# A change to a kernel

A Trainium2 kernel in Tile. Each change is traced through the code before it is run; then its result is given, and at the end why.

## The inputs

From the reference program:

~~~python
D_MODEL = 1024
BATCH = 1
SEQ = 512
DEPTH = 1
GRID_W = 64
CTX_LEN = 256
NA_HEADS = 8
NA_HEAD_DIM = 64
NA_WIN_ROWS = 8
NA_WIN_COLS = 16
GDN_HEADS = 4
GDN_HEAD_DIM = 128
GDN_CONV = 5
GDN_CHUNK = 64
D_FF = 2816
N_MOD = 9
ROPE_THETA = 10000.0
LN_EPS = 1e-6
NORM_EPS = 1e-6
DEEPNORM_ALPHA = (2 * DEPTH) ** 0.25
DEEPNORM_BETA = (8 * DEPTH) ** -0.25
NA_W = NA_HEADS * NA_HEAD_DIM
GDN_W = GDN_HEADS * GDN_HEAD_DIM
IN_SIZES = (NA_W, NA_W, NA_W, 3 * GDN_W, GDN_W, 2 * GDN_HEADS, 2 * GDN_HEADS, D_MODEL, D_MODEL)
kernel_name = 'hybrid_natten_gdn_macaron_dit_layer'
_drawn_inputs = setup_inputs
def setup_inputs(seed: int = 0) -> dict:
    key = jax.random.key(seed)
    ks = jax.random.split(key, 22)
    f32 = jnp.float32
    def nrm(k, shape, scale=1.0):
        return jax.random.normal(k, shape, f32) * scale
    n_in = sum(IN_SIZES)
    dt = jnp.exp(jax.random.uniform(ks[14], (DEPTH, 2, GDN_HEADS), f32, math.log(1e-3), math.log(1e-1)))
    return {
        'x': nrm(ks[0], (BATCH, SEQ, D_MODEL)),
        'c': nrm(ks[1], (BATCH, D_MODEL)),
        'ctx': nrm(ks[2], (BATCH, CTX_LEN, D_MODEL)),
        'c_ctx': nrm(ks[3], (D_MODEL,)),
        'w_ada': nrm(ks[4], (DEPTH, D_MODEL, N_MOD * D_MODEL), 0.5 * D_MODEL ** -0.5),
        'b_ada': nrm(ks[5], (DEPTH, N_MOD * D_MODEL), 0.02),
        'ln_g': 1.0 + nrm(ks[6], (DEPTH, 3, D_MODEL), 0.02),
        'ln_b': nrm(ks[7], (DEPTH, 3, D_MODEL), 0.02),
        'ffn1_w_in': nrm(ks[8], (DEPTH, D_MODEL, 2 * D_FF), D_MODEL ** -0.5),
        'ffn1_w_out': nrm(ks[9], (DEPTH, D_FF, D_MODEL), DEEPNORM_BETA * D_FF ** -0.5),
        'w_in': nrm(ks[10], (DEPTH, D_MODEL, n_in), D_MODEL ** -0.5),
        'na_rpb': nrm(ks[11], (DEPTH, NA_HEADS, 2 * NA_WIN_ROWS - 1, 2 * NA_WIN_COLS - 1), 0.1),
        'gdn_conv_w': nrm(ks[12], (DEPTH, GDN_CONV, 3 * GDN_W), GDN_CONV ** -0.5),
        'gdn_a_log': jnp.log(jax.random.uniform(ks[13], (DEPTH, 2, GDN_HEADS), f32, 1.0, 16.0)),
        'gdn_dt_bias': dt + jnp.log(-jnp.expm1(-dt)),
        'gdn_norm_w': 1.0 + nrm(ks[15], (DEPTH, GDN_HEAD_DIM), 0.02),
        'w_pa': nrm(ks[16], (DEPTH, NA_W, D_MODEL), NA_W ** -0.5),
        'w_pb': nrm(ks[17], (DEPTH, GDN_W, D_MODEL), GDN_W ** -0.5),
        'w_o': nrm(ks[18], (DEPTH, D_MODEL, D_MODEL), DEEPNORM_BETA * D_MODEL ** -0.5),
        'ffn2_w_in': nrm(ks[19], (DEPTH, D_MODEL, 2 * D_FF), D_MODEL ** -0.5),
        'ffn2_w_out': nrm(ks[20], (DEPTH, D_FF, D_MODEL), DEEPNORM_BETA * D_FF ** -0.5),
    }
def setup_inputs(seed=0):
    import zlib
    import numpy as np
    out = dict(_drawn_inputs(seed))
    spreads = {}
    factors = {'ctx': 5.743,
     'c_ctx': 3.452,
     'b_ada': 7.221,
     'na_rpb': 8.0,
     'gdn_a_log': 5.941,
     'gdn_dt_bias': 3.325,
     'gdn_norm_w': 8.0}
    for name, (base, spread) in spreads.items():
        noise = np.random.default_rng([zlib.crc32(name.encode()), seed]).standard_normal(out[name].shape)
        drawn = base * np.exp(spread * noise) if base else spread * noise
        out[name] = __import__('jax').numpy.asarray(drawn.astype(out[name].dtype))
    for name, factor in factors.items():
        out[name] = (out[name] * factor).astype(out[name].dtype)
    return out
~~~

## The kernel

This version passes the check below. Parts that the changes do not touch are left out, as marked.

~~~python
from contextlib import nullcontext
import math
from contextlib import ExitStack
import numpy as np
import concourse.bass as bass
import concourse.tile as tile
from concourse import mybir
F32 = mybir.dt.float32
F32R = mybir.dt.float32r
AF = mybir.ActivationFunctionType
ALU = mybir.AluOpType
AX = mybir.AxisListType.X
PSUM = bass.MemoryType.PSUM
DRAM = bass.MemoryType.DRAM
P = 128
D = 1024
KT = D // P
NX = 512
NCT = 256
# ... lines 20 to 36 left out
def _win_index():
    tiles, idx = [], {}
    for name, n in (("k", 4), ("v", 4), ("q", 4), ("va", 4), ("ka", 4), ("qa", 4), ("z", 4), ("ga", 8), ("gb", 8)):
        for m in range(n):
            idx[(name, m)] = len(tiles)
            tiles.append(SEC[name] + m * P)
    return tiles, idx
WIN_COLS, WIN_IDX = _win_index()
def body(ctx, tc, I, out, dbg=None):
    nc = tc.nc
    V, S, G, T = nc.vector, nc.scalar, nc.gpsimd, nc.tensor
# ... lines 48 to 59 left out
    def tl(p, shape, tag, bufs=1, dt=F32):
        uid[0] += 1
        return p.tile(list(shape), dt, name=f"{tag}_{uid[0]}", tag=tag, bufs=bufs)
# ... lines 63 to 67 left out
    dp, close_dp = pool("dp", space=DRAM)
# ... lines 69 to 76 left out
    bcol = tl(cp, [P, 72], "bcol")
    colx = tl(cp, [P, 72], "colx")
    colc = tl(cp, [P, 72], "colc")
    marks = {}
    def rsqrt_eps(sp, src, n, scale=None, eng=G):
        ve = tl(sp, [P, n], f"ve{n}", 4)
        if scale is None:
            marks["ve"] = eng.tensor_scalar(ve[:], src, EPS, None, op0=ALU.add).ins
        else:
            G.tensor_scalar(ve[:], src, scale, EPS, op0=ALU.mult, op1=ALU.add)
        rs = tl(sp, [P, n], f"rs{n}", 4)
        G.tensor_tensor(rs[:], ve[:], mhalf[:, 0:n], ALU.pow)
        return rs
    def ln_stats(sp, src):
        st = tl(sp, [P, 2, 6], "bst", 4)
        V.bn_stats(st[:, 0, :], src[:, 0:512])
        V.bn_stats(st[:, 1, :], src[:, 512:1024])
        mv = tl(sp, [P, 2], "bmv", 4)
        V.bn_aggr(mv[:], st[:])
        return mv, rsqrt_eps(sp, mv[:, 1:2], 1, eng=V)
    def ln_norm(sp, dst, src, act=False, eng=V):
        mv, rs = ln_stats(sp, src)
        if act:
            nb = tl(sp, [P, 1], "nb", 4)
            marks["nb"] = V.tensor_scalar(nb[:], mv[:, 0:1], rs[:, 0:1], -1.0, op0=ALU.mult, op1=ALU.mult).ins
            marks["y"] = S.activation(dst, src[:], AF.Identity, bias=nb[:, 0:1], scale=rs[:, 0:1]).ins
        else:
            eng.tensor_scalar(dst, src[:], mv[:, 0:1], rs[:, 0:1], op0=ALU.subtract, op1=ALU.mult)
    def split(src, hi, lo, behind=()):
        with tc.issue_after(behind[0]) if behind and behind[0] else nullcontext():
            S.copy(hi, src)
        with tc.issue_after(behind[1]) if behind else nullcontext():
            marks["lo"] = V.tensor_tensor(lo, src, hi.bitcast(F32), ALU.subtract).ins
    def to_u(tp, pp, xn, uh, ul, c0, scale, shift, tag="u32", behind=()):
        u32 = tl(tp, [P, KT, P], tag)
        for hb in range(2):
            ps = tl(pp, [P, 4, P], "ps", 8)
            for q in range(4):
                k = hb * 4 + q
                T.transpose(ps[:, q, :], xn[:, k * P:(k + 1) * P], ident)
            for q in range(4):
                k = hb * 4 + q
                S.activation(u32[:, k, :], ps[:, q, :], AF.Identity, bias=shift[:, k:k + 1], scale=scale[:, k:k + 1])
            ks = slice(hb * 4, hb * 4 + 4)
            split(u32[:, ks], uh[:, ks, c0:c0 + P], ul[:, ks, c0:c0 + P], behind)
        return u32
    class Stream:
        def __init__(self, wp, srcs, bufs, ahead):
            self.wp, self.srcs, self.bufs, self.ahead = wp, list(srcs), bufs, ahead
            self.q, self.i, self.extra, self.raw, self.behind = [], 0, {}, None, {}
        def fill(self, n):
            while len(self.q) < n and self.i < len(self.srcs):
                src, p, bufs, rp, rb = self.srcs[self.i], self.wp, self.bufs, self.wp, self.bufs
                if isinstance(src, tuple):
                    if src[1] not in self.extra:
                        return
                    p, bufs, rp, rb = self.extra[src[1]]
# ... lines 134 to 140 stand in the diff
                self.q.append((hi, lo))
                self.i += 1
        def get(self, ahead=None):
            self.fill((self.ahead if ahead is None else ahead) + 1)
            return self.q.pop(0)
    def mm3(ps, wh, wl, uh, ul, nk=KT):
        for k in range(nk):
            mm3k(ps, wh, wl, uh, ul, k, nk)
    def mm3k(ps, wh, wl, uh, ul, k, nk=KT):
        a, b = wh[:, k * P:k * P + P], wl[:, k * P:k * P + P]
        T.matmul(ps, a, uh[:, k, :], start=(k == 0), stop=False)
        T.matmul(ps, a, ul[:, k, :], start=False, stop=False)
        marks["mm"] = T.matmul(ps, b, uh[:, k, :], start=False, stop=(k == nk - 1)).ins
    def down(pp, ws, hs, ntt, kl, pre=(), between=None, after=None, pieces=0, post=(), n=None):
        banks = [[tl(pp, [P, 512], "ps", 8) for _ in range(2)] for _ in range(ntt)]
        done = [0] * ntt
        def one(i, t, wh, wl, cols=((0, 0, 512), (1, 0, 512)), first=None, last=None):
            hh, hl = hs[i]
            if first is None:
                first, last = done[t] == 0, done[t] == nk - 1
                done[t] += 1
            sl = slice(t * P, (t + 1) * P)
            for j, (a, b) in enumerate(((hh, wh), (hh, wl), (hl, wh))):
                for d, c0, c1 in cols:
                    T.matmul(banks[t][d][:, c0:c1], a[:, sl], b[:, d * 512 + c0:d * 512 + c1], start=first and j == 0, stop=last and j == 2)
# ... lines 166 to 171 left out
            if between:
                between(j)
        tail = list(post)
        if kl:
            ws.fill(kl)
            tail = [(i, ws.get(0)) for i in range(n - kl, n)] + tail
        if tail:
            for t in range(ntt):
                if pieces and t == ntt - 1:
                    n = 1024 // pieces
                    for c in range(0, 1024, n):
                        for j, (i, w) in enumerate(tail):
                            one(i, t, *w, ((c // 512, c % 512, c % 512 + n),), False, j == len(tail) - 1)
                    continue
                for j, (i, w) in enumerate(tail):
                    one(i, t, *w)
                    if after:
                        after(t, j, banks[t])
        return banks, tail
# ... lines 191 to 198 stand in the diff
        g = tl(p, [P, D], "lng")
        b = tl(p, [P, D], "lnb")
        nc.sync.dma_start(g[:], I["ln_g"][i:i + 1, :].broadcast_to([P, D]))
        nc.sync.dma_start(b[:], I["ln_b"][i:i + 1, :].broadcast_to([P, D]))
        return g, b
    def post_ln(sp, t, g, b):
        mv, rs = ln_stats(sp, t)
        V.scalar_tensor_tensor(t[:], t[:], mv[:, 0:1], g[:], op0=ALU.subtract, op1=ALU.mult)
        marks["x2"] = V.scalar_tensor_tensor(t[:], t[:], rs[:, 0:1], b[:], op0=ALU.mult, op1=ALU.add).ins
    def ffn_unit(tp, pp, A, B, uh, ul, n, hh, hl):
        pa = tl(pp, [P, n], "ps", 8)
        pb = tl(pp, [P, n], "ps", 8)
        mm3(pa[:], A[0], A[1], uh, ul)
        mm3(pb[:], B[0], B[1], uh, ul)
        glu(tp, pa, pb, n, hh, hl)
    gated_by = [None]
    def glu(tp, pa, pb, n, hh, hl):
        s = tl(tp, [P, NX], "fs", 2)
# ... lines 217 to 224 stand in the diff
        for d in range(2):
            T.matmul(ps[d][:], one_row[:], r[0:1, w, d * 512:(d + 1) * 512], start=True, stop=True)
# ... lines 227 to 233 stand in the diff
                raw = raw_of[0]()
# ... lines 235 to 241 stand in the diff
                V.scalar_tensor_tensor(col[:, sl], col[:, sl], float(sec % 3 == 1), bcol[:, sl], op0=ALU.add, op1=ALU.add)
                if (w, sec) in gates:
                    rows_due.append((col[:, sl], gates[(w, sec)]))
            yield
    def secs(col, s):
        return col[:, s * 8:s * 8 + 8]
    wp, close_wp = pool("w")
    WB = 2
    wx, close_wx = pool("w1x")
    cr, close_cr = pool("cr1")
    crow = tl(cr, [P, 2, D], "crow")
    N1 = 8
    N2 = NF - N1
    CX = 384
    L0, L1, K0, K1 = slice(0, CX), slice(CX, 2 * CX), slice(0, 4), slice(4, 8)
    up, close_up = pool("u1")
    tl(up, [P, 16], "gap")
    uh = tl(up, [P, KT, 2 * CX], "uh", 1, F32R)
    ul = tl(up, [P, KT, 2 * CX], "ul", 1, F32R)
# ... lines 261 to 265 left out
    tp, close_tp = pool("t1")
# ... lines 267 to 269 left out
    def raw1():
        raws[0] += 1
        k = raws[0] % 5
        return tl(tp, [P, D], "wr") if k == 0 else tl(tp, [P, D], "ra", 2) if k > 2 else tl(wp, [P, D], "wr", WB)
    def rows(w, ks):
        return [w[k * P:(k + 1) * P, :] for k in ks]
    def tok_src(kind, t):
        return I["x" if kind == "x" else "ctx"][t * P:(t + 1) * P, :]
    xn = {"x": [], "c": []}
    def modulate_k(pp, kind, k):
        w, col, c0, n = (0, colx, 0, NX) if kind == "x" else (1, colc, NX, NCT)
        for sec in range(2):
            raw = raw1()
            nc.sync.dma_start(raw[:], I["w_adaT"][sec * KT + k])
            dot_cols(tp, raw, crow[:, w], col, sec * 8 + k)
        for sec in range(2):
            s = sec * 8 + k
            V.scalar_tensor_tensor(col[:, s:s + 1], col[:, s:s + 1], float(sec), bcol[:, s:s + 1], op0=ALU.add, op1=ALU.add)
        ps = tl(pp, [P, n], "ps", PSB[0])
        for t, x_t in enumerate(xn[kind]):
            T.transpose(ps[:, t * P:(t + 1) * P], x_t[:, k * P:(k + 1) * P], ident)
        u32 = ur[k][:].rearrange("p a n -> p (a n)")[:, c0:c0 + n]
        S.activation(u32, ps[:], AF.Identity, bias=col[:, k:k + 1], scale=col[:, 8 + k:9 + k])
        split(u32, uh[:, k, c0:c0 + n], ul[:, k, c0:c0 + n])
    def order1():
        t = lambda fs: [I["up1"][2 * f + j] for f in fs for j in range(2)]
        dn = lambda a, b: rows(I["dn1"], range(a, b))
        o = t(range(F0, N1)) + t(range(N1)) + dn(0, N1) + dn(0, N1 - 2)
        return [(w, "x") if j % 3 == 1 else w for j, w in enumerate(o)]
    def h_x():
        h = tl(hxp, [P, 2, NX], "hx", N1, F32R)
        return h[:, 0], h[:, 1]
    def h_c():
# ... lines 303 to 310 stand in the diff
    for t in range(4):
        x_t = tl(st0, [P, D], f"x{t}")[:]
        (nc.scalar if t % 2 else nc.sync).dma_start(x_t, tok_src("x", t))
        xn["x"].append(x_t)
    nc.scalar.dma_start(ident, I["ident"])
    spread_crow(pp0, crow, 0)
    for x_t in xn["x"]:
        ln_norm(tp, x_t, x_t, act=True)
    nc.sync.dma_start(bcol[:], I["b_col"])
    w0, acc0 = [], []
    raw0 = [tl(tp, [P, 3, 512], "s")[:].rearrange("p a n -> p (a n)")[:, 0:D], tl(hxp, [P, 2, NX], "hx", N1, F32R)[:].rearrange("p a n -> p (a n)").bitcast(F32)]
    def start_f(f):
        for j in range(2):
            raw = raw0[j]
            nc.sync.dma_start(raw, I["up1"][2 * f + j])
            if 2 * f + j < 3:
                hi, lo = [(tl(wp, [P, D], n, WB, F32R) if 2 * f + j < 2 else tl(wx, [P, D], n, 1, F32R))[:] for n in ("wh", "wl")]
            else:
                hi, lo = [tl(hxp, [P, 2, NX], "hx", N1, F32R)[:].rearrange("p a n -> p (a n)") for _ in range(2)]
            split(raw, hi, lo)
            w0.append((hi, lo))
            acc0.append(tl(pp0, [P, NX], "acc", 2 * F0))
    def start_mm(i, k):
        (wh, wl), ps, sl = w0[i], acc0[i][:], slice(k * P, (k + 1) * P)
        T.matmul(ps, wh[:, sl], uxh[:, k, :], start=(k == 0), stop=False)
        T.matmul(ps, wh[:, sl], uxl[:, k, :], start=False, stop=False)
        T.matmul(ps, wl[:, sl], uxh[:, k, :], start=False, stop=(k == KT - 1))
# ... lines 338 to 345 left out
    for f in range(F0):
        hx.append(h_x())
        glu(tp, acc0[2 * f], acc0[2 * f + 1], NX, *hx[-1])
    close_pp0()
    PSB[0] = 8
    pp, close_pp = pool("pp1", space=PSUM)
    ws = Stream(wp, order1(), WB, 1)
    ws.raw = raw1
    ws.extra["x"] = (wx, 1, None, 0)
    spread_crow(pp, crow, 1)
    for t in range(2):
        raw = raw1()
        nc.sync.dma_start(raw[:], tok_src("c", t))
        xn["c"].append(tl(st0, [P, D], f"x{t}")[:])
        ln_norm(tp, xn["c"][t], raw, act=True)
    gates = {k: tl(dp, [8, P], "gate")[:] for k in ((0, 2), (1, 2), (0, 5), (0, 8))}
    ada_tp, ada_raw, rows_due = [tp], [raw1], []
    ada = ada_gen(ada_tp, ada_raw, crow)
    def rows_out(p, tag, bufs):
        while rows_due:
            to_row(tl(p, [P, 512], tag, bufs)[0:8, 0:P], pp, *rows_due.pop(0))
    def ada_step(n=1, behind="lo"):
        marks["dot"] = marks[behind]
        for _ in range(n):
            next(ada, None)
    for f in range(F0, N1):
        hx.append(h_x())
# ... lines 373 to 379 stand in the diff
        for o, i0, i1 in ((a, b, a), (b, d, b), (d, d, a), (c, c, d)):
            V.tensor_tensor(o, i0, i1, ALU.subtract)
        split(b, uh[:, k, L1], ul[:, k, L1])
        for i, t in ((5, a), (6, d), (4, c)):
            trow[i, k] = r = row_tile(F32R)
            split(t, r[:, 0], r[:, 1])
    close_st0()
    hcp, close_hcp = pool("hc1", "right")
# ... lines 388 to 401 stand in the diff
        def __init__(self, f):
            self.f, self.w = f, {}
            self.ra, self.rb = tl(tp, [P, D], "ra", 2), tl(wp, [P, D], "wr", WB)
            nc.sync.dma_start(self.ra[:], I["up1"][2 * f])
            nc.sync.dma_start(self.rb[:], I["up1"][2 * f + 1])
        def keep(self, src, hi, lo, ns):
            split(src, hi, lo)
            for j, n in enumerate(ns):
                c = slice(512 * j, 512 * j + 512)
                self.w[n] = hi[:, c], lo[:, c]
        def prep_a(self):
            self.keep(self.ra[:], tl(wx, [P, D], "wh", 1, F32R)[:], tl(wx, [P, D], "wl", 1, F32R)[:], (1, 2))
        def prep_s(self):
            s, rb = sraw[0], self.rb
            V.tensor_tensor(s[:, 0:512], rb[:, 0:512], rb[:, 512:], ALU.add)
            V.tensor_tensor(s[:, 512:D], s[:, 0:512], self.ra[:, 0:512], ALU.subtract)
            self.keep(s[:, 0:D], tl(wp, [P, D], "wh", WB, F32R)[:], tl(wp, [P, D], "wl", WB, F32R)[:], (5, 6))
        def prep_3(self):
            s = sraw[0]
            V.tensor_tensor(s[:, D:], self.ra[:, 512:], s[:, 512:D], ALU.subtract)
            self.keep(s[:, D:], tl(tp, [P, 512], "fs", 2, F32R)[:], tl(tp, [P, 512], "fs", 2, F32R)[:], (3,))
# ... lines 423 to 426 left out
        def product(self, i):
            ps = tl(pp, [P, CX], "ps", 8)
# ... lines 429 to 435 left out
        def run(self, r):
# ... lines 437 to 457 left out
            marks["h"] = V.tensor_tensor(c1[:], c1[:], c2[:], ALU.mult).ins
            nc.gpsimd.dma_start(hd[self.f - N1].rearrange("p (a n) -> p a n", a=2), c1[:])
            if r:
                r.prep_b()
    sraw = [tl(tp, [P, 3, 512], "s")[:].rearrange("p a n -> p (a n)")]
    g = []
    def load_g(w):
        g[:] = [tl(tp, [P, 512], "fs", 2) for _ in range(2)]
        row = gates[(w, 2)].rearrange("k p -> (k p)")[None]
        for d in range(2):
            nc.sync.dma_start(g[d][:], row[:, d * 512:(d + 1) * 512].broadcast_to([P, 512]))
    for kind, n, hs in (("x", 4, hx), ("c", 2, hc)):
        if kind == "c":
            load_g(1)
        banks, tail = down(pp, ws, hs, n, 2 if kind == "x" else 0, tail if kind == "c" else (), between=t_sums if kind == "x" else None)
        if kind == "c":
            fs = [Seven(N1), Seven(N1 + 1)]
            fs[0].prep_a()
            fs[0].prep_s()
        for t in range(n):
            xr = tl(hxp, [P, 2, NX], "hx", N1, F32R)[:].rearrange("p a n -> p (a n)").bitcast(F32)
            nc.sync.dma_start(xr, tok_src(kind, t))
            tmp = tl(tp, [P, D], "adap")
            for d in range(2):
                sl = slice(d * 512, (d + 1) * 512)
                V.tensor_tensor(tmp[:, sl], banks[t][d][:], g[d][:], ALU.mult)
                V.scalar_tensor_tensor(xr[:, sl], xr[:, sl], ALPHA, tmp[:, sl], op0=ALU.mult, op1=ALU.add)
            nc.gpsimd.dma_start(accd[t + 4 * (kind == "c")], xr)
# ... lines 486 to 490 left out
    hd = tl(dp, [N2, P, 2 * CX], "hd")
    parts = [[row_tile(F32) for _ in range(2)], [tl(sgp, [P, 2, CX], f"c{i}") for i in range(2)]]
    whole = {n: (uh[:, ks, ns], ul[:, ks, ns]) for n, ks, ns in ((1, K0, L0), (2, K1, L0), (3, K1, L1), (7, K0, L1))}
    moved = {i: [(whole[i][0][:, k], whole[i][1][:, k]) if i in whole else (trow[i, k][:, 0], trow[i, k][:, 1]) for k in range(4)] for i in range(1, 8)}
    raws2 = [0]
    def raw2():
        raws2[0] += 1
        return tl(tp, [P, D], "wr") if raws2[0] % 2 else tl(sgp, [P, D], "wr")
    ada_raw[0] = raw2
    fs[0].prep_3()
    fs[0].prep_b()
    for f in range(N2):
        fs[f].run(fs[f + 1] if f + 1 < N2 else None)
        if f + 2 < N2:
            fs.append(Seven(N1 + f + 2))
        ada_step(ADA2[f], "h")
    close_sg()
    close_tp()
# ... lines 509 to 533 stand in the diff
    def u2(p, pp, kind, t, y):
        uh, ul, col = (uxh, uxl, colx) if kind == "x" else (uch, ucl, colc)
        to_u(p, pp, y, uh, ul, t * P, secs(col, 4), secs(col, 3))
    wp2, close_wp2 = pool("w1b")
    NT = 4
    o = rows(I["dn1"], range(N1, NF - NT))
    o = [(w, "x") if j % 3 == 2 else w for j, w in enumerate(o)] + [(w, "tail") for w in rows(I["dn1"], range(NF - NT, NF))]
    o += [(w, "x") if j % 3 == 2 else w for j, w in enumerate(rows(I["dn1"], range(N1, NF - KL1)), len(o))]
    ws = Stream(wp, o, WB, 1)
    ws.extra = {"x": (wx, 1, wp, WB), "tail": (wp2, NT, wp, WB)}
    hx, hc = [], []
    def h_load(t, src):
        nc.sync.dma_start(t[:, 1].bitcast(F32), src)
        split(t[:, 1].bitcast(F32), t[:, 0], t[:, 1])
        return t[:, 0], t[:, 1]
    def h_split(n):
        while len(hx) < min(n, N2):
            hx.append(h_load(tl(hxp, [P, 2, NX], "hx", NHX, F32R), hd[len(hx), :, 0:NX]))
    def h_split_c(n):
        while len(hc) < min(n, N2):
            hc.append(h_load(tl(hcp, [P, 2, NCT], "hc", N2, F32R), hd[len(hc), :, NX:]))
# ... lines 555 to 563 stand in the diff
    for _ in ada:
        pass
    close_ad()
    close_hxp()
    ux, close_ux = pool("u2x", "right")
    uc, close_uc = pool("u2c", "right")
    fc, close_fc = pool("fc", "right")
    uxh = tl(ux, [P, KT, NX], "uxh", 1, F32R)
    uxl = tl(ux, [P, KT, NX], "uxl", 1, F32R)
    uch = tl(uc, [P, KT, NCT], "uch", 1, F32R)
# ... lines 574 to 581 stand in the diff
    x1c = [tl(fc, [P, D], f"x1c{t}") for t in range(2)]
    for t in range(2):
        nc.gpsimd.dma_start(x1c[t][:], accd[4 + t])
# ... lines 585 to 594 stand in the diff
    for h in range(4):
        order += [("ab", 0)] * (h == 2) + [("q", h), ("k", h), ("v", h), ("ka", h), ("va", h)]
    FILLS = [(n, 0) for n in ("qa", "ka", "va")] + [(n, m) for m in range(8) for n in ("ga", "gb")]
    FILLS += [(n, m) for m in range(1, 4) for n in ("qa", "ka", "va")]
    order += FILLS
    order += [(n, m) for n in ("pb", "pa") for m in range(8)]
    src = [I["wab"] if n == "ab" else I["w" + n][m] if n in ("pa", "pb") else I["win"][WIN_IDX[(n, m)]] for n, m in order]
    ws2 = Stream(wp, [(w, "a") if j < 24 and j % 3 == 2 else w for j, w in enumerate(src)], WB, 2)
    ws2.fill(2)
    close_wp2()
    close_lp()
    close_hcp()
    close_accp()
    close_cr()
    close_wx()
    pm, PMB = pp, ["ps", 8]
    kcd = tl(dp, [4, P, NCT], "kcd")
    vcd = tl(dp, [4, P, 2, P], "vcd")
    obd = tl(dp, [4, P, NX], "obd")
    zd, qad, kad, vad = [tl(dp, [4, P, NX], n) for n in ("zd", "qad", "kad", "vad")]
    gcd = tl(dp, [48, P], "gcd")[:]
    gad = tl(dp, [8, P, NX], "gad")
    gbd = tl(dp, [8, P, NX], "gbd")
# ... lines 618 to 632 left out
    def fill_spill(p, name, m, dst, parts=1):
# ... lines 634 to 640 left out
        if name == "qa":
            S.activation(t[:].rearrange("p (b r c) -> p r b c", b=4, c=16), px[:].rearrange("p (r b c) -> p r b c", b=4, c=16), AF.Copy, scale=0.125)
        elif name in ("ka", "va"):
            S.copy(t[:], px[:])
        else:
            S.activation(t[:], px[:], AF.Tanh, scale=0.5)
# ... lines 647 to 652 left out
    nc.sync.dma_start(nw[:, 0:1], I["norm_w"])
    cst = tl(gd, [P, C_U], "cst")
    nc.sync.dma_start(cst[:], I["cst"][:, 0:C_U])
# ... lines 656 to 669 left out
    nc.sync.dma_start(sums[:], I["cst"][:, C_U:C_N])
    dtb = tl(ga_, [P, 8], "dtb")
    nc.sync.dma_start(dtb[:], I["dt_bias"].broadcast_to([P, 8]))
    aex = tl(ga_, [P, 8], "aex")
    nc.sync.dma_start(aex[:], I["a_log"].broadcast_to([P, 8]))
    cw = tl(ga_, [P, 12, 5], "cw")
    nc.sync.dma_start(cw[:], I["conv_w"])
    rope = tl(ga_, [P, 2, 4, P], "rope")
    nc.sync.dma_start(rope[:], I["rope"])
# ... lines 679 to 683 left out
    def decay():
# ... lines 685 to 691 left out
        ps = tl(pg, [P, 2, 6, 16], "pg", 5)
# ... lines 693 to 696 left out
        for d in range(2):
            S.activation(beta[:, d], ps[:, d, :, 8 + 4 * d:12 + 4 * d], AF.Exp, scale=-1.0)
# ... lines 699 to 724 left out
        ps = tl(pg, [P, 2, 24], "pg", 5)
# ... lines 726 to 730 left out
        row = tl(ga_, [48, P], "row")
        S.copy(row[:], pt[:])
        nc.sync.dma_start(gcd, row[:])
        ps = tl(pg, [P, 2, 24], "pg", 5)
# ... lines 735 to 742 left out
    def conv(px, pc, j):
# ... lines 744 to 750 left out
        S.activation(C[:, lo:], R[:, lo:772], AF.Copy, scale=cw[:, j, 0:1])
# ... lines 752 to 756 left out
        ps = tl(pg, [P, n, P], "pg", 5)
# ... lines 758 to 760 left out
    def l2n(ps, dst, n):
        sq = tl(ga_, [P, 4, P], "sq", 2)
        S.activation(sq[:, 0:n], ps[:], AF.Square)
        ss = tl(ga_, [P, 4], "ss", 2)
        V.tensor_reduce(ss[:, 0:n], sq[:, 0:n], AX, ALU.add)
        rs = rsqrt_eps(ga_, ss[:, 0:n], n)
        V.tensor_tensor(dst, ps[:], rs[:, :, None].to_broadcast([P, n, P]), ALU.mult)
# ... lines 768 to 781 left out
        ps = to_tok(C, 0, 2)
        l2n(ps, ktok[h][:, 0:2], 2)
        ps = to_tok(C, 260, 4)
# ... lines 785 to 800 left out
    def unit_q(h):
        C = conv(win_x(win_w("q", h)), None, h)
        yield
        ps = to_tok(C, 260, 4)
# ... lines 805 to 808 left out
        ps = tl(pg, [P, 4, P], "pg", 5)
        for t in range(4):
            T.transpose(ps[:, t, :], kn[:, t, :], ident)
        S.activation(qT[h][:], ps[:], AF.Copy, scale=128.0 ** -0.5)
    def unit_kc(m):
        pc = win_c(win_w("ka", m))
        c = tl(ga_, [P, NCT], "vsc", 2)
        S.copy(c[:], pc[:])
        nc.sync.dma_start(kcd[m], c[:])
        yield
    def unit_vc(m):
        pc = win_c(win_w("va", m))
        c = tl(ga_, [P, NCT], "vsc", 2)
        S.copy(c[:], pc[:])
        yield
        ps = tl(pg, [P, 2, P], "pg", 5)
        for q in range(2):
            T.transpose(ps[:, q, :], c[:, q * P:(q + 1) * P], ident)
        t = tl(ga_, [P, 2, P], "vcs")
        V.tensor_copy(t[:], ps[:])
        nc.sync.dma_start(vcd[m], t[:])
    ys = []
    for m in range(4):
# ... lines 832 to 838 stand in the diff
    u2(fc, pp, "c", 0, ys[0])
    next(units[0])
    with tc.issue_after(marks["mm"]):
        T.matmul(tl(pp, [P, 512], "ps", 8)[:, 0:64], uxh[:, 0, 0:P], uxh[:, 0, 0:64], start=True, stop=True)
    u2(fc, pp, "c", 1, ys[1])
    close_fc()
    close_pp()
    pm, close_pm = pool("pm", space=PSUM)
    pg, close_pg = pool("pg", space=PSUM)
    PMB[:] = "pm", 3
    for j in range(1, len(units) + 4):
        for lag in (0, 1, 4):
            if 0 <= j - lag < len(units):
                next(units[j - lag], None)
    close_ga()
    close_wa()
    ws.ahead = 1
    close_uc()
    close_pg()
# ... lines 858 to 868 left out
    def mm(*a, **k):
        last[0] = T.matmul(*a, **k).ins
    def mt(*a):
        last[0] = T.transpose(*a).ins
# ... lines 873 to 879 left out
    def turn(kind, i):
        due[0] += RATE[kind][i]
        while due[0] >= 1:
            due[0] -= 1
            with tc.issue_after(last[0]):
# ... lines 885 to 887 left out
    kqd = tl(dp, [2, 2, 2, P, 512], "kqd")[:]
# ... lines 889 to 960 left out
    def inverse(bi, st, rd, Bts):
# ... lines 962 to 977 left out
        py = tl(pgq, [P, 4, 32], "pi", 2)
# ... lines 979 to 997 left out
        for b, r in enumerate(blk):
# ... lines 999 to 1001 left out
            S.activation(Tt[q, sysm(b), r], p1[q], AF.Copy, scale=-1.0)
        hb = [slice(0, 64), slice(64, 128)]
        py = tl(pgq, [P, 4, 64], "pi", 2)
# ... lines 1005 to 1017 left out
        for b in range(2):
            S.activation(Tt[hb[1 - b], sysm(b), hb[b]], p1[hb[1 - b]], AF.Copy, scale=-1.0)
# ... lines 1020 to 1025 left out
    def scan_step(p, s, Tt, At, Sst):
# ... lines 1027 to 1029 left out
        if Sst is not None:
# ... lines 1031 to 1037 left out
            rs = [r[:, m] for m in range(4)]
        else:
            rs = [vtok[2 * p + i][:, c] for (d, c, i) in mats]
        pv = tl(pgq, [P, 4, P], "pc", 2)
        for m in range(4):
            mm(pv[:, m, :], Tt[m], rs[m], start=True, stop=True)
# ... lines 1044 to 1047 left out
        if s < 5:
            kt = tl(gq, [P, 4, P], "ktail")
            for m, (d, c, i) in enumerate(mats):
                S.activation(kt[:, m], ktok[2 * p + i][:, c], AF.Copy, scale=etg[:, d, s, 2 * p + i:2 * p + i + 1])
# ... lines 1052 to 1080 left out
    def gdn_out(p):
        oacc = oaccs[p]
        for t2 in range(2):
            o = oacc[:, 2 * t2:2 * t2 + 2].rearrange("p t i c -> p (t i) c")
            sq = tl(gq, [P, 4, P], "r", 2)
            S.activation(sq[:], o, AF.Square)
            ss = tl(gq, [P, 4], "ss", 2)
            V.tensor_reduce(ss[:], sq[:], AX, ALU.add)
            rs = rsqrt_eps(gq, ss[:], 4, 1.0 / 128.0)
            V.tensor_tensor(o, o, rs[:, :, None].to_broadcast([P, 4, P]), ALU.mult)
        for i in range(2):
# ... lines 1092 to 1095 left out
            S.activation(o, ps[:].rearrange("p t c -> p (t c)"), AF.Copy, scale=nw[:, 0:1])
# ... lines 1097 to 1099 left out
    def grams(bi):
        bd = tl(dp, [16 * MSTR], f"bd{bi}")[:]
        rds[bi] = tl(dp, [64, 1024], f"rd{bi}")[:]
# ... lines 1103 to 1134 left out
    def att_load(p, m):
        qk = []
        for n, c, src in (("qa", NX, qad), ("ka", NX, kad), ("kc", NCT, kcd)):
            hi, lo = tl(p, [P, c], n + "h", 1, F32R), tl(p, [P, c], n, 1, F32R)
            nc.sync.dma_start(lo[:].bitcast(F32), src[m])
            S.copy(hi[:], lo[:].bitcast(F32))
            G.tensor_tensor(lo[:], lo[:].bitcast(F32), hi[:].bitcast(F32), ALU.subtract)
            qk.append((hi[:], lo[:]))
        bias = tl(p, [P, 3, 2, 256], "bias")
        nc.sync.dma_start(bias[:], I["na_bias"][:, :, 2 * m:2 * m + 2, :].rearrange("t p h k -> p t h k"))
# ... lines 1145 to 1150 left out
        return *qk, bias, w
# ... lines 1152 to 1190 left out
    def attend(m, qa, ka, kc, bias, w, between):
# ... lines 1192 to 1195 left out
        for b in range(4):
# ... lines 1197 to 1203 left out
            between(m, b, last.ins)
            V.tensor_tensor(sc[:, :, 0:256], sc[:, :, 0:256], bias[:, (0, 1, 1, 2)[b]], ALU.add)
            nm = tl(na_, [P, 2], "nm", 4)
            V.tensor_reduce(nm[:], sc[:], AX, ALU.max, negate=True)
            pr = tl(na_, [P, 2, 512], "pr", 2)
            sm = tl(na_, [P, 2], "sm", 4)
            for i in range(2):
                S.activation(pr[:, i], sc[:, i], AF.Exp, bias=nm[:, i:i + 1], accum_out=sm[:, i:i + 1])
# ... lines 1212 to 1214 left out
            for i in range(2):
                pt = tl(pg, [P, 4, P], "pt", 2)
                for q in range(4):
                    T.transpose(pt[:, q, :], pr[:, i, q * P:(q + 1) * P], ident)
                pT = tl(na_, [P, 4, P], "pT", 4)
                S.copy(pT[:], pt[:])
                pts.append(pT)
# ... lines 1222 to 1252 left out
        ps = tl(pm, [P, NX], *PMB)
# ... lines 1254 to 1257 left out
    def between(m, b, scores):
        if m == 3:
            wso.fill(b + 1)
        if (m, b) in SLOTS:
            with tc.issue_after(scores):
# ... lines 1263 to 1265 left out
    for m in range(4):
        if m == 3:
# ... lines 1268 to 1271 left out
            wso = Stream(wp, [(w, k) if k else w for w, k in zip(rows(I["w_o"], range(KT)), ("b", "b", "b", "b", "o", "o", "o", ""))], WB, 1)
# ... lines 1273 to 1284 left out
    NH = 4
# ... lines 1286 to 1292 left out
        gt, ps = gated("pa", gad, m, oah, oal)
# ... lines 1294 to 1298 left out
    pp, close_pp = pool("pp3", space=PSUM)
    x2d = tl(dp, [4, P, D], "x2d")
# ... lines 1301 to 1305 left out
    lp, close_lp = pool("l3")
    gx = tl(lp, [P, D], "gx")
    bcast_row(gx, gates[(0, 5)])
    lng, lnb = load_ln(lp, 1)
    def finish2(t, banks):
        x2 = tl(lp, [P, D], "xr", 2)
        nc.gpsimd.dma_start(x2[:], x1d[t])
        for d in range(2):
            sl = slice(d * 512, (d + 1) * 512)
            h = tl(lp, [P, 512], "h1")
            V.tensor_tensor(h[:], banks[d][:], gx[:, sl], ALU.mult)
            V.scalar_tensor_tensor(x2[:, sl], x2[:, sl], ALPHA, h[:], op0=ALU.mult, op1=ALU.add)
        post_ln(lp, x2, lng, lnb)
        if "x2" in dbg:
            nc.sync.dma_start(dbg["x2"][t * P:(t + 1) * P, :], x2[:])
        y = tl(lp, [P, D], "y1", 2)
        ln_norm(lp, y[:], x2, act=True)
        nc.scalar.dma_start(x2d[t], x2[:])
        return y
    u32s = {}
    def u3(t, y):
        u32s[t] = to_u(lp if t < 3 else lp2, pp, y, uxh, uxl, t * P, secs(colx, 7), secs(colx, 6),
                       behind=(None, norms[3]["ve"]) if t == 2 else ())
    def u3_sums():
        lo, hi = slice(0, 4), slice(4, 8)
        us = []
        for t in (2, 3):
            sl = slice((t - 2) * P, (t - 1) * P)
            a, b = tl(lp, [P, D], "y1", 2)[:].rearrange("p (k c) -> p k c", k=KT), u32s[t]
            V.tensor_tensor(a, uxh[:, :, sl].bitcast(F32), uxl[:, :, sl].bitcast(F32), ALU.add)
            for o, i0, i1 in ((a[:, lo], b[:, lo], a[:, lo]), (b[:, lo], b[:, hi], b[:, lo]), (b[:, hi], b[:, hi], a[:, lo]), (a[:, hi], a[:, hi], b[:, hi])):
                V.tensor_tensor(o, i0, i1, ALU.subtract)
            us.append((sl, a, b))
        for sl, a, b in us:
            for src, (h, l) in ((a, t14), (b[:], t32)):
                split(src, h[:, :, sl], l[:, :, sl])
    ys, norms = [], []
    def after(t, j, banks):
        if j == KT - 1:
            ys.append(finish2(t, banks))
            norms.append(dict(marks))
        if t > 1 and j == JU:
            u3(t - 2, ys[t - 2])
    JU, FU = 2, (1, 3)
    down(pp, wso, [(yh[:, k], yl[:, k]) for k in range(KT)], 4, KT, after=after)
# ... lines 1351 to 1361 left out
    src = [I["up2"][i] for i in range(2 * NH)]
    ws = Stream(wp, [(w, key(j)) if key(j) else w for j, w in enumerate(src)], WB, 2)
    ws.extra = {"b": (wb, 4, wp, WB), "c": (wc, 2, wp, WB)}
    ws.behind = {j: (norms[t]["y"], norms[u][m]) for j, t, u, m in ((2, 1, 2, "nb"), (3, 1, 2, "nb"), (4, 2, 3, "x2"), (5, 2, 3, "x2"), (6, 2, 3, "nb"), (7, 2, 3, "nb"))}
    def h2(p, n):
        hs.append((tl(p, [P, NX], "hh", n, F32R), tl(p, [P, NX], "hl", n, F32R)))
# ... lines 1368 to 1370 left out
    for i in range(2):
        sl = slice(256 * i, 256 * i + 256)
        for f, h in enumerate(hh0):
            if i == 0:
                w0.append((ws.get(), ws.get(2 * NH - 2 - 2 * f)))
                if f in FU:
                    u3(2 + FU.index(f), ys[2 + FU.index(f)])
            ffn_unit(lp, pp, *w0[f], uxh[:, :, sl], uxl[:, :, sl], 256, h[0][:, sl], h[1][:, sl])
            if i and f == 0:
                with tc.issue_after(gated_by[0]):
# ... lines 1381 to 1384 left out
    tp, close_tp = pool("t2")
    sw, close_sw = pool("sw")
    def blocks(f):
        ra, rb = tl(wp, [P, D], "wr", WB), tl(sw, [P, D], "rb", 2)
        nc.sync.dma_start(rb[:], I["up2"][2 * f + 1])
        nc.sync.dma_start(ra[:], I["up2"][2 * f])
        a11, a12, a21, a22 = ra[:, 0:512], ra[:, 512:1024], rb[:, 0:512], rb[:, 512:1024]
        s, sl, sh = [tl(sw, [P, 3, 512], n, b, d) for n, b, d in (("s", 1, F32), ("sl", 2, F32R), ("sh", 2, F32R))]
# ... lines 1393 to 1399 left out
        split(s[:, 0], sh[:, 0], sl[:, 0])
        split(s[:, 1:], sh[:, 1:], sl[:, 1:])
        split(rb[:], bh[:], bl[:])
        S_ = lambda j: (sh[:, j], sl[:, j])
# ... lines 1404 to 1416 left out
    def seven(w):
        sn = tl(tp, [P, 4, 256], "sn", 2)
        def made(i):
            ps = tl(pp, [P, 256], "ps", 8)
# ... lines 1421 to 1436 left out
    def whole():
# ... lines 1438 to 1440 left out
        hs.append(hc.pop(0))
        return hs[-1]
    def plain(f):
        w = []
        for j, (rp, rn, p, n) in enumerate(((wp, "wr", wp, ("wh", "wl")), (sw, "rb", sw, ("bh", "bl")))):
            raw = tl(rp, [P, D], rn, 2)
            nc.sync.dma_start(raw[:], I["up2"][2 * f + j])
            w.append([tl(p, [P, D], x, 2, F32R) for x in n])
            split(raw[:], *[x[:] for x in w[-1]])
        return w
    def eight(w):
        pa, pb = tl(pp, [P, NX], "ps", 8), tl(pp, [P, NX], "ps", 8)
        mm3(pa[:], *w[0], uxh, uxl)
        mm3(pb[:], *w[1], uxh, uxl)
        s = tl(tp, [P, 2 * NX], "sn", 2)
        S.activation(s[:, 0:NX], pa[:], AF.Silu)
        V.tensor_tensor(whole(), s[:, 0:NX], pb[:], ALU.mult)
    take = lambda f: (eight, plain(f)) if (f - NH) % 6 == 5 else (seven, blocks(f))
    ready = [take(NH), take(NH + 1)]
    for f in range(NH, NF):
        do, w = ready.pop(0)
        do(w)
        if f + 2 < NF:
            ready.append(take(f + 2))
    close_sw()
    close_tp()
    close_up2()
    close_up()
    wd, close_wd = pool("w5")
# ... lines 1470 to 1477 stand in the diff
    hs[NH:] = []
# ... lines 1479 to 1484 stand in the diff
        h = tl(lp, [P, D], "h4", 2)
        n, m = (512, D) if t < 3 else (D // PIECES, 512)
        st = tl(lp, [P, PIECES, 6], "bst", 4)
        x2 = tl(lp, [P, D], "x2", 2)
        nc.sync.dma_start(x2[:], x2d[t])
        for i, c in enumerate(range(0, D, n)):
            sl = slice(c, c + n)
            V.tensor_tensor(h[:, sl], banks[t][c // 512][:, c % 512:c % 512 + n], gx[:, sl], ALU.mult)
            V.scalar_tensor_tensor(h[:, sl], x2[:, sl], ALPHA, h[:, sl], op0=ALU.mult, op1=ALU.add)
            V.bn_stats(st[:, i, :], h[:, sl])
        mv = tl(lp, [P, 2], "bmv", 4)
        V.bn_aggr(mv[:], st[:, 0:D // n])
        rs = rsqrt_eps(lp, mv[:, 1:2], 1, eng=V)
        for c in range(0, D, m):
            sl = slice(c, c + m)
            V.scalar_tensor_tensor(h[:, sl], h[:, sl], mv[:, 0:1], lng[:, sl], op0=ALU.subtract, op1=ALU.mult)
        for c in range(0, D, m):
            sl = slice(c, c + m)
            V.scalar_tensor_tensor(h[:, sl], h[:, sl], rs[:, 0:1], lnb[:, sl], op0=ALU.mult, op1=ALU.add)
            nc.sync.dma_start(out[t * P:(t + 1) * P, sl], h[:, sl])
# ... lines 1505 to 1548 left out
def layout(inputs):
# ... lines 1550 to 1557 left out
    a["w_adaT"] = g["w_ada"][0].T.reshape(9 * KT, P, D)
# ... lines 1559 to 1581 left out
def kernel(**inputs):
# ... lines 1583 to 1585 left out
    arrays, I = {}, {}
    for name, a in layout(inputs).items():
        arrays[f"in_{name}_dram"] = a
        I[name] = nc.dram_tensor(f"in_{name}_dram", a.shape, mybir.dt.from_np(a.dtype), kind="ExternalInput").ap()
    out = nc.dram_tensor("out_0_dram", (NX, D), F32, kind="ExternalOutput").ap()
    with tile.TileContext(nc, schedule_with_timeline_sim=True) as tc:
        with ExitStack() as ctx:
            body(ctx, tc, I, out)
    r = _run(nc, [arrays], core_ids=[0])
    return r.results[0]["out_0_dram"].reshape(1, NX, D)
~~~

## The check

Each version is built for the chip and then run in the instruction-level simulator with its race detector on. The run must end, and the outputs must be finite and agree with the reference within bounds. A version can fail by a data race, a semaphore race, a deadlock, NaN or inf, wrong values, a read of memory that it has not written, or a refusal by the build. The simulator fills memory that was never written with NaN and refuses most reads of bytes that still belong to an earlier tile. Tile gives a tile its slot at its first write; tiles of one tag take their slots in the order in which the code first writes them, while other ready work may be reordered; a deadlock over slots is found when the kernel is built. The race detector takes semaphore waits and drains, with what follows from them, as order. Queue order serves between TensorE's matmuls and transposes, except in the row-tile case below; on another engine it does not order a compute instruction's write after an earlier compute instruction's read, whatever the distance. It also counts as data races, when nothing orders them, two engines on one PSUM bank and 32-partition quadrant, reads included; two matmuls from different row tiles of one tiling mode into one bank and quadrant; and two Pool instructions in which different Q7 cores both read or both write the same 16 partitions, the cores being counted from each operand's start partition. A wait on an engine's compute instruction covers its earlier compute instructions. Most reads of SBUF or PSUM bytes last written under another tensor's name are refused, padding included.

## Change 1, to the kernel above

~~~diff
--- before.py
+++ after.py
@@ -134,7 +134,7 @@
                     src = src[0]
                 c = src.shape[-1]
                 raw = self.raw() if self.raw else tl(rp, [P, D], "wr", rb)
-                nc.sync.dma_start(raw[:, 0:c], src)
+                marks["raw"] = nc.sync.dma_start(raw[:, 0:c], src).ins
                 hi = tl(p, [P, D], "wh", bufs, F32R)
                 lo = tl(p, [P, D], "wl", bufs, F32R)
                 split(raw[:, 0:c], hi[:, 0:c], lo[:, 0:c], self.behind.get(self.i, ()))
@@ -191,8 +191,8 @@
     def to_row(t, pp, cols, row):
         ps = tl(pp, [8, P], "ps", 8)
         T.transpose(ps[:], cols, ident)
-        S.activation(t, ps[:], AF.Copy, scale=0.5)
-        nc.sync.dma_start(row, t)
+        S.activation(t[:], ps[:], AF.Copy, scale=0.5)
+        nc.sync.dma_start(row, t[:])
     def bcast_row(dst, row):
         nc.sync.dma_start(dst[:], row.rearrange("k p -> (k p)")[None].broadcast_to([P, D]))
     def load_ln(p, i):
@@ -217,8 +217,8 @@
         S.activation(s[:, 0:n], pa[:], AF.Silu)
         gated_by[0] = V.tensor_tensor(s[:, 0:n], s[:, 0:n], pb[:], ALU.mult).ins
         split(s[:, 0:n], hh[:, 0:n], hl[:, 0:n])
-    def dot_cols(tp, raw, crow, col, c):
-        pr = tl(tp, [P, D], "adap")
+    def dot_cols(tp, raw, crow, col, c, alone=False):
+        pr = raw if alone else tl(tp, [P, D], "adap")
         V.scalar_tensor_tensor(pr[:], raw[:], 1.0, crow, op0=ALU.mult, op1=ALU.mult, accum_out=col[:, c:c + 1])
     def spread_crow(pp, r, w):
         ps = [tl(pp, [P, 512], "ps", PSB[0]) for _ in range(2)]
@@ -227,7 +227,7 @@
         for d in range(2):
             S.activation(r[:, w, d * 512:(d + 1) * 512], ps[d][:], AF.Silu)
     def ada_gen(tps, raw_of, crow):
-        for sec in range(2, 9):
+        for sec in range(2, 8):
             which = [(0, colx)] + ([(1, colc)] if sec < 5 else [])
             sl = slice(sec * 8, sec * 8 + 8)
             for k in range(KT):
@@ -235,7 +235,7 @@
                 nc.sync.dma_start(raw[:], I["w_adaT"][sec * KT + k])
                 with tc.issue_after(marks["dot"]):
                     for w, col in which:
-                        dot_cols(tps[0], raw, crow[:, w], col, sec * 8 + k)
+                        dot_cols(tps[0], raw, crow[:, w], col, sec * 8 + k, sec > 4)
                 if k < KT - 1:
                     yield
             for w, col in which:
@@ -303,8 +303,8 @@
         h = tl(hcp, [P, 2, NCT], "hc", N1, F32R)
         return h[:, 0], h[:, 1]
     F0, KC, KL1, KL2 = 3, 2, 6, 6
-    ADA2 = (2,) * 10 + (1, 1, 1, 0)
-    ADA3 = (3, 3, 3, 3, 3, 3, 2, 2)
+    ADA2 = (2, 1, 2, 1, 2, 1, 2, 2, 2, 2, 2, 2, 2, 2)
+    ADA3 = (2, 2, 2, 2, 2, 2, 2, 2)
     PSB = [2]
     pp0, close_pp0 = pool("pp0", space=PSUM)
     nc.scalar.dma_start(crow[0:1], I["c_row"])
@@ -373,7 +373,7 @@
         ffn_unit(tp, pp, ws.get(), ws.get(), uxh, uxl, NX, *hx[-1])
         for k in range(KC * (f - F0), min(KC * (f - F0 + 1), KT)):
             modulate_k(pp, "c", k)
-    ada_step(2)
+        ada_step(1 + (f == N1 - 1))
     trow = {}
     def sums(k):
         a, b, c, d = ur[k][:, 0], ur[k][:, 1], ur[k + 4][:, 0], ur[k + 4][:, 1]
@@ -388,14 +388,17 @@
     for f in range(N1):
         hc.append(h_c())
         ffn_unit(tp, pp, ws.get(), ws.get(), uch, ucl, NCT, *hc[-1])
-        ada_step(f < 6)
+        ada_step(f in (0, 2))
     rows_out(tp, "fs", 2)
     accd = tl(dp, [6, P, D], "accd")
+    sild = tl(dp, [1, D], "sild")
+    nc.gpsimd.dma_start(sild[:], crow[0:1, 0])
     def t_sums(j):
         if j < 4:
             with tc.issue_after(marks["lo"]):
                 sums(j)
-        ada_step()
+        else:
+            ada_step()
         if j == 0:
             load_g(0)
     class Seven:
@@ -509,25 +512,39 @@
     close_up()
     accp, close_accp = pool("acc1")
     accx = [tl(accp, [P, D], f"ax{t}") for t in range(4)]
-    for t in range(4):
-        nc.gpsimd.dma_start(accx[t][:], accd[t])
     hcp, close_hcp = pool("hc1")
     lp, close_lp = pool("l1")
     gx = tl(lp, [P, D], "g")
     bcast_row(gx, gates[(0, 2)])
     x1d = tl(dp, [4, P, D], "x1d")
     def evac1(p, banks, acc, out, g):
+        out_sum, nm = tl(p, [P, 2], "os", 6), tl(p, [P, 1], "nm", 6)
         for d in range(2):
             sl = slice(d * 512, (d + 1) * 512)
             h = tl(p, [P, 512], "h1", 2)
             V.tensor_tensor(h[:], banks[d][:], g[:, sl], ALU.mult)
-            V.tensor_tensor(out[:, sl], h[:], acc[:, sl], ALU.add)
-    def finish1(p, kind, t, h):
-        post_ln(p, h, lng, lnb)
+            V.scalar_tensor_tensor(out[:, sl], h[:], 1.0, acc[:, sl], op0=ALU.mult, op1=ALU.add, accum_out=out_sum[:, d:d + 1])
+        V.tensor_scalar(nm[:], out_sum[:, 0:1], out_sum[:, 1:2], -1.0 / D, op0=ALU.add, op1=ALU.mult)
+        return nm
+    def spread(p, src, nm):
+        sq = tl(p, [P, D], "sq")
+        ss = tl(p, [P, 1], "ss", 4)
+        S.activation(sq[:], src[:], AF.Square, bias=nm[:, 0:1], accum_out=ss[:, 0:1])
+        return rsqrt_eps(p, ss[:, 0:1], 1, 1.0 / D)
+    def finish1(p, kind, t, h, nm):
+        rs = spread(p, h, nm)
+        V.scalar_tensor_tensor(h[:], h[:], nm[:, 0:1], lng[:], op0=ALU.add, op1=ALU.mult)
+        s = tl(p, [P, 1], "s1", 4)
+        V.scalar_tensor_tensor(h[:], h[:], rs[:, 0:1], lnb[:], op0=ALU.mult, op1=ALU.add, accum_out=s[:, 0:1])
         if f"x1{kind}" in dbg:
             nc.sync.dma_start(dbg[f"x1{kind}"][t * P:(t + 1) * P, :], h[:])
+        nm = tl(p, [P, 1], "nm", 4)
+        V.tensor_scalar(nm[:], s[:], -1.0 / D, None, op0=ALU.mult)
+        rs = spread(p, h, nm)
+        nb = tl(p, [P, 1], "nb", 4)
+        V.tensor_tensor(nb[:], nm[:], rs[:], ALU.mult)
         y = tl(p, [P, D], "y1", 2)
-        ln_norm(p, y[:], h, act=True)
+        S.activation(y[:], h[:], AF.Identity, bias=nb[:, 0:1], scale=rs[:, 0:1])
         if kind == "x":
             nc.scalar.dma_start(x1d[t], h[:])
         return y
@@ -555,9 +572,12 @@
     def h_next(j):
         h_split(j + 7)
         h_split_c(2 * j + 2)
+        if j > 3:
+            with tc.issue_after(marks["raw"]):
+                nc.sync.dma_start(accx[j - 4][:], accd[j - 4])
         ada_step(ADA3[j])
     ad, close_ad = pool("ada1")
-    ada_tp[0], ada_raw[0] = ad, lambda: tl(ad, [P, D], "wr", 2)
+    ada_tp[0], ada_raw[0] = ad, lambda: tl(ad, [P, D], "wr", 4)
     h_split(4)
     bx, tail = down(pp, ws, hx, 4, KL1, between=h_next, n=N2)
     h_split_c(N2)
@@ -574,8 +594,7 @@
     ucl = tl(uc, [P, KT, NCT], "ucl", 1, F32R)
     tl(uc, [P, 16], "gap")
     lng, lnb = load_ln(fc, 0)
-    for t in range(4):
-        evac1(lp, bx[t], accx[t], accx[t], gx)
+    nms = [evac1(lp, bx[t], accx[t], accx[t], gx) for t in range(4)]
     rows_out(lp, "h1", 2)
     gc = tl(lp, [P, D], "g")
     bcast_row(gc, gates[(1, 2)])
@@ -585,10 +604,10 @@
     def between(j):
         if j in FIN1:
             t = FIN1.index(j)
-            u2(fc, pp, "x", t, finish1(fc, "x", t, accx[t]))
+            u2(fc, pp, "x", t, finish1(fc, "x", t, accx[t], nms[t]))
     def after(t, j, banks):
         if j == NT - 1:
-            evac1(lp, banks, x1c[t], x1c[t], gc)
+            nms.append(evac1(lp, banks, x1c[t], x1c[t], gc))
     FIN1 = (0, 2, 5, 8)
     down(pp, ws, hc, 2, 0, tail[:-NT], between, after, post=tail[-NT:], n=N2)
     order = [("z", m) for m in range(4)]
@@ -832,7 +851,7 @@
         for _ in fill_spill(ga_, "z", m, zd):
             pass
         if m > 1:
-            ys.append(finish1(fc, "c", len(ys), x1c[len(ys)]))
+            ys.append(finish1(fc, "c", len(ys), x1c[len(ys)], nms[4 + len(ys)]))
     units = []
     for h in range(4):
         units += [decay()] * (h == 2) + [unit_q(h), unit_k(h), unit_v(h), unit_kc(h), unit_vc(h)]
@@ -1470,8 +1489,8 @@
     hd, close_hd = pool("h3")
     lp, close_lp = pool("l4")
     gx = tl(lp, [P, D], "gx")
-    bcast_row(gx, gates[(0, 8)])
     lng, lnb = load_ln(lp, 2)
+    arow = tl(lp, [P, D], "arow")
     ws = Stream(wp, [(w, "d") if j % 6 > 1 else w for j, w in enumerate(rows(I["dn2"], range(NF)))], WB, 2)
     ws.extra = {"d": (wd, 4, wp, WB)}
     raw = hs[NH:]
@@ -1479,6 +1498,18 @@
     def between(j):
         for h in raw[2 * j:2 * j + 2]:
             split(h, *[t[:] for t in h2(hd, 13)])
+        if j == 4:
+            nc.sync.dma_start(arow[:], sild.broadcast_to([P, D]))
+        if 4 < j < 13:
+            c = 59 + j
+            raw8 = tl(lp, [P, D], "x2", 2)
+            with tc.issue_after(marks["raw"]):
+                nc.sync.dma_start(raw8[:], I["w_adaT"][c])
+            dot_cols(lp, raw8, arow[:], colx, c, True)
+        if j == 13:
+            V.tensor_tensor(colx[:, 64:72], colx[:, 64:72], bcol[:, 64:72], ALU.add)
+            to_row(tl(lp, [8, P], "row8"), pp, colx[:, 64:72], gates[(0, 8)])
+            bcast_row(gx, gates[(0, 8)])
     PIECES = 2
     banks, _ = down(pp, ws, hs, 4, KL2, between=between, pieces=PIECES, n=NF)
     for t in range(4):
~~~

### Trace

1. The hunks, in diff order.
 - `fill`: `marks["raw"]` records the weight load on the SP queue. No buffer changes.
 - `to_row`: `t` becomes `t[:]`. It still takes one PSUM tile, tag "ps", 8 slots, and one DMA to a DRAM row.
 - `dot_cols`: `alone` makes the product overwrite `raw` and skips tag "adap".
 - `ada_gen`: sections 2..7 instead of 2..8. `alone` is set for `sec > 4`.
 - `ADA2`, `ADA3`, the f loops, `t_sums`: the schedule of ada steps.
 - `sild`: a DRAM tile [1, D], written from `crow[0:1, 0]`.
 - `accx` loads: moved from before `hcp` into `h_next`, j = 4..7.
 - `evac1`: new tags "os" and "nm", 6 slots each, in pool `p`. It returns `nm`.
 - `spread`, `finish1`: Square with accumulator. Tags "sq", "ss", "s1", "nm", "nb" in `fc`.
 - `ada_raw`: "wr" in `ad` goes from 2 to 4 slots.
 - `nms`: passed to the x and c calls of `finish1`.
 - Last phase: `arow`, "row8"; section 8 dot products at j = 5..12; `to_row` and `bcast_row` at j = 13.

2. Is section 2 finished before `rows_out(tp, "fs", 2)`? A section takes 8 calls of `next`: seven yields for k = 0..6, then one after the column update. The loop over f = 3..7 gives 1+1+1+1+2 = 6, and `ada_step(f in (0, 2))` gives 2. The total is 8, so both gates of section 2 are in `rows_due`. Closed.

3. Are sections 3 to 7 complete? `t_sums` now steps at j = 4, 5, since n - kl = 8 - 2 = 6 trips, giving 10. `ADA2` sums to 25 over N2 = 14 entries, giving 35. `ADA3` adds 16, giving 51 against the 48 needed, and `for _ in ada: pass` drains any rest. Step 32 ends section 5, so everything run in `ad` has `sec > 4` and uses no "adap" there. The pool holds 16 KiB of "wr" against 12 KiB for the earlier two "wr" plus "adap". The full total cannot be formed.

4. Does the in-place product in `dot_cols` destroy data still needed? For `sec > 4`, `which` is `[(0, colx)]`, one pass per `raw`. Input and output are the same elements at the same step. It closes on that single-entry list.

5. `sild`: who writes it? `spread_crow(pp0, crow, 0)` puts silu into all partitions of `crow[:, 0]`, and `nc.gpsimd.dma_start(sild[:], crow[0:1, 0])` copies it long before `close_cr()`. Both sides are F32, so nothing casts. `sild.broadcast_to` is called on the tile rather than on `sild[:]`; the printed code shows no other case of this, so it stays unknown builder behaviour and carries no weight.

6. `accx`: is each tile written before `evac1` reads it? `h_next(j)` loads `accx[j - 4]` for j > 3. The down call has n = N2 = 14 and kl = KL1 = 6, so j = 0..7 and t = 0..3 are all loaded. `marks["raw"]` is on the SP queue, as is the new DMA, and was set by earlier fills. Closed.

7. Is the arithmetic of `evac1` and `finish1` right? The two half sums go to `out_sum` columns 0 and 1, and their sum times -1/D is the negative mean. Square with bias `nm` accumulates the centred squares, and `1.0 / D` with EPS gives the variance term. The second norm uses `s` in the same way; `nb = nm * rs` equals -mean * rs. The accumulator already gives the sum in `dot_cols`. Values agree.

8. Where do the `nm` tiles of the c tokens live, and for how long? `nms.append(evac1(lp, banks, x1c[t], x1c[t], gc))` takes them from `lp`, pool "l1". The code then runs `close_lp()`, and only later `finish1(fc, "c", len(ys), x1c[len(ys)], nms[4 + len(ys)])`. Two [P, 1] tiles are read after their pool has been closed and newer pools opened. The slot count of 6 covers the six tiles but not the closing. `pool` is left out. It is a possible fault, not a certain one.

9. The last phase, PSUM occupancy. `down(pp, ws, hs, 4, KL2, between=between, pieces=PIECES, n=NF)` begins with `banks = [[tl(pp, [P, 512], "ps", 8) for _ in range(2)] for _ in range(ntt)]`. With ntt = 4 that is 8 tiles of 512 fp32, 2 KiB each, one bank each. The Trainium skill's PSUM page gives 8 banks of 2 KiB per partition, so these tiles fill tag "ps" and the whole of PSUM.

10. Are all eight live at j = 13? The main loop runs j = 0..15, since 22 - 6 = 16. Its matmul lines are left out, but the tail settles the matter: for t = 3, `one(i, t, *w, (...), False, ...)` passes `first=False`, so t = 3 was started in the main loop. For t = 0..2, `first` is `done[t] == 0`, and `done` is only compared with `nk - 1` for the last product, so each must also have taken its share of the 22 products there. The accumulations stay open until the tail, trips 16..21, and the tiles are read by the code after `down`.

11. What does j = 13 ask for? `to_row(tl(lp, [8, P], "row8"), pp, colx[:, 64:72], gates[(0, 8)])` runs `ps = tl(pp, [8, P], "ps", 8)` and `T.transpose(ps[:], cols, ident)`. This is the ninth tile of the tag, padded to a bank. Its first write needs the slot of a `banks` tile to be released.

12. Can a bank be released without that transpose? The release of `banks[t][d]` follows its last reader, `V.tensor_tensor(h[:, sl], banks[t][c // 512][...], gx[:, sl], ALU.mult)`. `gx` is now written only by `bcast_row(gx, gates[(0, 8)])` at j = 13, from the DRAM row that `to_row` fills out of its `ps`. The chain is: transpose waits for a bank release, the release waits for the multiply, the multiply waits for `gx`, `gx` waits for the gate row, and the row waits for the transpose. That is a closed cycle of true dependences.

13. Could reordering break it? The transpose might be hoisted as ready work, but tiles of one tag are first written in code order. The eight `banks` tiles precede it, and it also needs section 8 from trips 5..12. The earlier `rows_out(lp, "h1", 2)` differs: it comes after `bx` has been read by `evac1` with a `gx` already loaded. The two `down` calls for c tokens hold only 4 banks. No such escape exists in the last phase.

14. Remaining places. At j = 5..12 `c = 59 + j` gives 64..71, which are the section 8 rows and columns, and `w_adaT` has 72 entries. "x2" with 2 slots rotates freely, since each product ends its tile's use. `bcol[:, 64:72]` is added once, matching a gate section. `row8` is [8, P] and fits `gates[(0, 8)]`.

15. Weighing. The closed-pool read in step 8 is possible. The slot cycle of steps 9 to 12 holds on every schedule and follows from 8 held banks plus one. Deadlocks over slots are found when the kernel is built, so it should be met before any simulated read. The forecast is a deadlock over the PSUM tag "ps", closed through `gx`.

Verdict before the run: it deadlocks (chance of passing: 3 in 100).

### Result

The version deadlocked.

~~~text
DeadlockException: Deadlock detected!
Tile x2_2653_14945 (needed by I-14946, InstDMACopy from kernel.py::1520) is waiting for a slot of tag 'x2' of pool 'l4' (bufs=2); all of that tag's slots are held by x2_2641_14907, x2_2647_14926.
Tile ps_2620_14672 (needed by I-14673, InstMatmult from kernel.py::193) is waiting for a slot of tag 'ps' of pool 'pp3' (bufs=8); all of that tag's slots are held by ps_2519_14133, ps_2520_14134, ps_2521_14135, ps_2522_14136, ps_2523_14137, ps_2524_14138, ps_2525_14139, ps_2526_14140.
If the tiles on a line above must be live at the same time, raise bufs= for their tag or give some of them another tag.
  line 1622, in kernel: with tile.TileContext(nc, schedule_with_timeline_sim=True) as tc:
~~~

## Trying a fix

Steps 9 to 12 found this fault. `ps_2620_14672`, wanted at `kernel.py::193` in `to_row`, is the ninth "ps" tile of `pp3`; `ps_2519_14133` to `ps_2526_14140` are `banks`. The "x2" line, `kernel.py::1520`, is the same `gx` wait seen from token 2.

~~~diff
--- before.py
+++ after.py
@@ -1509,5 +1509,8 @@
         if j == 13:
             V.tensor_tensor(colx[:, 64:72], colx[:, 64:72], bcol[:, 64:72], ALU.add)
-            to_row(tl(lp, [8, P], "row8"), pp, colx[:, 64:72], gates[(0, 8)])
+            row8 = tl(lp, [P, 8], "row8")
+            V.tensor_scalar(row8[:], colx[:, 64:72], 0.5, None, op0=ALU.mult)
+            for k in range(8):
+                nc.sync.dma_start(gates[(0, 8)][k][:, None], row8[:, k:k + 1])
             bcast_row(gx, gates[(0, 8)])
     PIECES = 2
~~~

The gate row is now halved on VectorE and stored column by column to DRAM, so no ninth PSUM tile is asked for and `gx` no longer waits for a bank; "x2" then rotates. `row8` shrinks from 512 to 32 bytes per partition. Risks are the builder's view of a [P, 1] DRAM destination and the `nm` tiles of the closed pool in step 8. The latter likely hold, since a later tile on those bytes waits for their last use. Chance of passing: 77 in 100.

The patched version passed the check.

The run confirms that the build ends and the values hold with the gate row stored by eight DMAs of one column each; it was not made on a chip. The patch cures the fault and keeps section 8 in the last phase. It gives up the TensorE transpose and the ScalarE copy out of PSUM, for a VectorE multiply and stores of single four-byte elements. The run also passed with the `nm` tiles of step 8.

## Why change 1 failed

The rule that decides, that a tile waits for a release when all slots of its tag are held, comes from the message; the count of eight is in both the message and the code.

In the version before, `bcast_row(gx, gates[(0, 8)])` stood before this `down` and its row was already written, so the multiplies that free the banks needed no ninth bank.

On a chip. The build stops while the instructions are being ordered, so no program exists and nothing reaches a chip.

The trace in hindsight. Steps 9 to 12 decided it.

Step 14 is false in `"x2" with 2 slots rotates freely`. That holds for the `raw8` tiles, but the final loop draws on the same tag, and the message shows both its slots held while its third tile waits.

Step 8's doubt about `nms` tiles from the closed "l1" and step 5's about `sild.broadcast_to` are settled for the check: the patched version keeps both and passes. Step 10 inferred the main loop's use of the banks around left-out lines; step 8 leaned on the unseen `pool`. The recounts of 8, 10, 35 and 51 against 48 ada steps hold.

To carry over. When work that takes a tile is moved to a place where other tiles of its tag are live, such as inside an accumulation, count the slots already held. If none is left, check whether every release needs the result of the moved work.
